# Engine hand-offs in the grouped main loop, a split first load, and the group and last-block epilogue spread over Pool and ACT

A Trainium2 kernel in Tile, reviewed for correctness before it was run.

## The reference

~~~python
import numpy as np
def setup_inputs():
    return {
        "x": np.random.randn(8192, 8192).astype(np.float32),
        "y": np.random.randn(8192, 8192).astype(np.float32),
    }
def reference(x: np.ndarray, y: np.ndarray) -> np.ndarray:
    x_norm = np.linalg.norm(x, axis=1, keepdims=True)
    y_norm = np.linalg.norm(y, axis=1, keepdims=True)
    return np.sum(x * y, axis=1) / (x_norm.squeeze() * y_norm.squeeze() + 1e-8)
import numpy as _np_drawn
_drawn = setup_inputs
def setup_inputs():
    _np_drawn.random.seed(166764961)
    return _drawn()
~~~

## The kernel before

This version passed the check below.

~~~python
from contextlib import ExitStack
import concourse.bass as bass
import concourse.tile as tile
from concourse import bass_utils, mybir
from concourse._compat import with_exitstack
FP32 = mybir.dt.float32
U8 = mybir.dt.uint8
ALU = mybir.AluOpType
ACTF = mybir.ActivationFunctionType
AX = mybir.AxisListType
EPS = 1e-8
XX, YY, XY = 0, 1, 2
def first_load_and_last_wait(nc):
    blocks = nc.m.functions[0].blocks
    body = next(b for b in blocks if any(i.opcode == "DMACopy" for i in b.instructions))
    load = next(i for i in body.instructions if i.opcode == "DMACopy")
    assert not load.sync_info.on_wait
    opening = blocks[0]
    head = list(opening.instructions)
    at = 1 + next(n for n, i in enumerate(head)
                  if i.opcode == "ISA" and i.engine == load.engine)
    body.instructions = [i for i in body.instructions if i.name != load.name]
    opening.instructions = head[:at] + [load] + head[at:]
    closing = blocks[-1]
    for b in blocks:
        waits = [i for i in b.instructions
                 if i.sync_info and any(
                     "stored" in (w.ant_name or "") for w in i.sync_info.on_wait)]
        if waits:
            b.instructions = [i for i in b.instructions if i.name not in {w.name for w in waits}]
            closing.instructions = waits + list(closing.instructions)
class Queue:
    def __init__(self, engine, sem):
        self.engine, self.sem, self.count, self.seen = engine, sem, 0, {}
    def wait(self, *marks):
        need = {}
        for sem, n in marks:
            if self.seen.get(id(sem), 0) < n:
                need[id(sem)] = (sem, max(n, need.get(id(sem), (sem, 0))[1]))
        for key, (sem, n) in need.items():
            self.engine.wait_ge(sem, n)
            self.seen[key] = n
    def done(self, ins):
        ins.then_inc(self.sem, 1)
        self.count += 1
        return self.sem, self.count
@with_exitstack
def kernel_body(
    ctx: ExitStack,
    tc: tile.TileContext,
    x: bass.AP,
    y: bass.AP,
    out: bass.AP,
):
    nc = tc.nc
    nc.at_finalize(first_load_and_last_wait)
    P = nc.NUM_PARTITIONS
    n_rows, K = x.shape
    nt = n_rows // P
    NB, SLOTS = 4, 3
    G = (nt - NB) // 2
    R = G // SLOTS
    SIDE, BANK, VJUNK = 4096, 512, 3072
    CUT = 2 * K - SIDE
    xg = x[0:G * 2 * P, :].rearrange("(r a p j) k -> r a p (j k)", a=SLOTS, p=P, j=2)
    yg = y[0:G * 2 * P, :].rearrange("(r a p j) k -> r a p (j k)", a=SLOTS, p=P, j=2)
    xv = x.rearrange("(t p) k -> t p k", p=P)
    yv = y.rearrange("(t p) k -> t p k", p=P)
    PIECES = [
        [("x", 8192, "A"), ("y", 8192, "A")],
        [("x", 8192, "A"), ("y", 8192, "A")],
        [("x", 8192, "A"), ("y", 4736, "A"), ("y", 3456, "A")],
        [("x", 3968, "A"), ("y", 3200, "A"), ("x", 2176, "A"), ("y", 640, "V"),
         ("y", 1024, "A"), ("y", 1280, "A"), ("x", 896, "A"), ("y", 896, "A"),
         ("x", 768, "A"), ("y", 384, "A"), ("y", 384, "A"), ("x", 384, "V"),
         ("y", 384, "A")],
    ]
    sb = ctx.enter_context(tc.tile_pool(name="sb", bufs=1))
    ps = ctx.enter_context(tc.tile_pool(name="ps", bufs=1, space=bass.MemoryType.PSUM))
    slots = [sb.tile([P, 2 * K], FP32, name=f"slot{s}") for s in range(SLOTS)]
    side = ps.tile([P, SIDE], FP32, name="side")
    junk = sb.tile([P, K], U8, name="junk")
    vjunk = sb.tile([P, VJUNK], U8, name="vjunk")
    gsum = sb.tile([P, 3, R, 2 * SLOTS], FP32, name="gsum")
    gnorm = sb.tile([P, 2, 2 * G], FP32, name="gnorm")
    gden = sb.tile([P, 2 * G], FP32, name="gden")
    part = sb.tile([P, 1], FP32, name="part")
    bsum = sb.tile([P, 3, NB], FP32, name="bsum")
    bnorm = sb.tile([P, 2, NB], FP32, name="bnorm")
    bden = sb.tile([P, NB], FP32, name="bden")
    base = sb.tile([P, 3], FP32, name="base")
    fin = sb.tile([P, 1], FP32, name="fin")
    ident = sb.tile([P, P], FP32, name="ident")
    dummy = sb.tile([P, 1], FP32, name="dummy")
    orow = sb.tile([G, P, 2], FP32, name="orow")
    dots = sb.tile([NB, P], FP32, name="dots")
    orl = sb.tile([NB, P], FP32, name="orl")
    def sem(name):
        return tc.alloc_semaphore(name)
    landed = [sem(f"landed{s}") for s in range(SLOTS)]
    for_act, for_dve = sem("for_act"), sem("for_dve")
    squared, x_squared, y_squared, partial, used = (
        sem(n) for n in ("squared", "x_squared", "y_squared", "partial", "used"))
    act, dve, pe, pool = (
        Queue(e, sem(n)) for e, n in (
            (nc.scalar, "act"), (nc.vector, "dve"), (nc.tensor, "pe"), (nc.gpsimd, "pool")))
    sp = Queue(nc.sync, None)
    def take(engine, s, n=1):
        engine.wait_ge(s, n).then_inc(s, -n)
    def square(src, acc, into=junk):
        return nc.scalar.activation(out=into, in_=src, func=ACTF.Square, accum_out=acc)
    def dot(a, b, acc, into, init=0.0):
        return nc.vector.tensor_tensor_reduce(
            out=into, in0=a, in1=b, scale=1.0, scalar=init, op0=ALU.mult, op1=ALU.add,
            accum_out=acc)
    def load(src, m):
        return nc.sync.dma_start(out=slots[m % SLOTS], in_=src).then_inc(landed[m % SLOTS], 16)
    again = [*landed, for_act, for_dve, squared, x_squared, y_squared, partial]
    class Piece:
        def __init__(self, b, n):
            self.which, self.w, self.engine = PIECES[b][n]
            before = [q for q in PIECES[b][:n] if q[0] == self.which]
            self.i, a = len(before), sum(q[1] for q in before)
            half = slots[b % SLOTS]
            xs, ys = half[:, a:a + self.w], half[:, K + a:K + a + self.w]
            self.x, self.src = xs, xs if self.which == "x" else ys
            self.dram = (xv if self.which == "x" else yv)[nt - NB + b, :, a:a + self.w]
            self.mark = (again.pop() if again and b == NB - 1 else sem(f"piece{b}_{n}"), 16)
    pieces = [[Piece(b, n) for n in range(len(PIECES[b]))] for b in range(NB)]
    with tc.tile_critical():
        load(xg[0, 0], 0)
        load(yg[0, 0], 1)
        load(xg[0, 1], 2)
        with nc.sync.Fori(0, R - 1) as r:
            for m in range(SLOTS, 3 * SLOTS):
                g, src = m // 2, (yg if m % 2 else xg)
                take(nc.sync, used)
                load(src[r + g // SLOTS, g % SLOTS], m)
        for m in range(2 * G - 3, 2 * G):
            sp.wait((used, m - 2 * G + SLOTS + 1))
            g, src = m // 2, (yg if m % 2 else xg)
            load(src[g // SLOTS, g % SLOTS], m)
        with nc.tensor.Fori(0, R):
            for m in range(2 * SLOTS):
                take(nc.tensor, landed[m % SLOTS], 16)
                nc.tensor.sem_inc(for_act, 1)
                nc.tensor.sem_inc(for_dve, 1)
        nc.scalar.memzero(dummy).then_inc(squared, 1)
        take(nc.scalar, squared)
        nc.scalar.sqrt(out=dummy, in_=dummy).then_inc(squared, 1)
        take(nc.scalar, squared)
        with nc.scalar.Fori(0, R) as r:
            for m in range(2 * SLOTS):
                s, q, c = slots[m % SLOTS], (YY if m % 2 else XX), m // 2 * 2
                take(nc.scalar, for_act)
                for j in range(2):
                    square(s[:, j * K:(j + 1) * K], gsum[:, q, r, c + j:c + j + 1]).then_inc(
                        squared, 1)
                    take(nc.scalar, squared)
                nc.scalar.sem_inc(y_squared if m % 2 else x_squared, 1)
        with nc.vector.Fori(0, R) as r:
            for a in range(SLOTS):
                xt, yt, c = slots[2 * a % SLOTS], slots[(2 * a + 1) % SLOTS], 2 * a
                take(nc.vector, for_dve)
                nc.vector.tensor_copy(out=side, in_=xt[:, CUT:])
                take(nc.vector, for_dve)
                take(nc.vector, x_squared)
                dot(xt[:, K:CUT], yt[:, K:CUT], part, xt[:, K:CUT]).then_inc(partial, 1)
                dot(xt[:, 0:K], yt[:, 0:K], gsum[:, XY, r, c:c + 1], xt[:, 0:K]).then_inc(
                    used, 1)
                take(nc.vector, partial)
                dot(side, yt[:, CUT:], gsum[:, XY, r, c + 1:c + 2], side, part).then_inc(
                    partial, 1)
                take(nc.vector, partial)
                take(nc.vector, y_squared)
                nc.vector.sem_inc(used, 1)
        pool.done(nc.gpsimd.memset(ident, 0.0))
        pool.wait((pool.sem, 1))
        identity = pool.done(nc.gpsimd.affine_select(
            out=ident, in_=ident, compare_op=ALU.not_equal, fill=1.0, base=0,
            pattern=[[-1, P]], channel_multiplier=1))
        class Ring:
            def __init__(self, tile_, queue):
                self.tile, self.queue, self.at, self.live = tile_, queue, 0, []
            def room(self, w):
                if self.at + w > self.tile.shape[-1]:
                    self.at = 0
                a, self.at = self.at, self.at + w
                old = [k for k in self.live if k[0] < a + w and k[1] > a]
                self.live = [k for k in self.live if k not in old] + [(a, a + w, None)]
                self.queue.wait(*[k[2] for k in old])
                return self.tile[:, a:a + w]
            def done(self, ins):
                a, b, _ = self.live.pop()
                mark = self.queue.done(ins)
                self.live.append((a, b, mark))
                return mark
        manys = {}
        for b in range(NB):
            ny = sum(1 for q in pieces[b] if q.which == "y")
            if ny > 1:
                m = max(len(pieces[b]) - ny, ny - 1 if b == NB - 1 else ny)
                parts = sb.tile([P, 3, m], FP32, name=f"parts{b}")
                manys[b] = parts, pool.done(nc.gpsimd.memset(parts, 0.0))
        ring = {"A": Ring(junk, act), "V": Ring(vjunk, dve)}
        def reciprocal(norm, den, squared, dotted):
            dve.wait(squared, dotted)
            m = dve.done(nc.vector.tensor_mul(out=den, in0=norm[:, 0], in1=norm[:, 1]))
            dve.wait(m)
            m = dve.done(nc.vector.tensor_scalar_add(out=den, in0=den, scalar1=EPS))
            dve.wait(m)
            return dve.done(nc.vector.reciprocal(out=den, in_=den))
        def flat(t):
            return t.rearrange("p q r c -> p q (r c)")
        def take_slot(b):
            if b < SLOTS:
                sp.wait((used, SLOTS + 1 + b))
            else:
                sp.wait(*freed[b - SLOTS])
        freed = {}
        stores = []
        last = NB - 1
        for b in range(NB):
            parts, m_zero = bsum[:, :, b:b + 1], None
            if b in manys:
                parts, m_zero = manys[b]
            take_slot(b)
            for p in pieces[b]:
                nc.sync.dma_start(out=p.src, in_=p.dram).then_inc(p.mark[0], 16)
            marks = []
            xmarks = []
            for n, p in enumerate(pieces[b]):
                chained = b == last and n == len(pieces[b]) - 1
                if not chained:
                    acc = parts[:, XX if p.which == "x" else YY, p.i:p.i + 1]
                    xy, init = parts[:, XY, p.i:p.i + 1], 0.0
                else:
                    dve.wait(*marks)
                    m_base = dve.done(nc.vector.tensor_reduce(
                        out=base, in_=parts, axis=AX.X, op=ALU.add))
                    acc, xy, init = fin, bsum[:, XY, b:b + 1], base[:, XY:XY + 1]
                zero = [m_zero] if m_zero else []
                if p.engine == "A":
                    act.wait(p.mark, *zero)
                    mk = ring["A"].done(square(p.src, acc, ring["A"].room(p.w)))
                else:
                    dve.wait(p.mark, *zero)
                    mk = ring["V"].done(dot(p.src, p.src, acc, ring["V"].room(p.w)))
                marks.append(mk)
                if p.which == "x":
                    xmarks.append((p.mark, mk))
                else:
                    over = p.w > VJUNK
                    dve.wait(p.mark, *zero, *[q[0] for q in xmarks],
                             *([q[1] for q in xmarks] if over else []),
                             *([m_base] if chained else []))
                    if over:
                        mk_dot = dve.done(dot(p.x, p.src, xy, p.x, init))
                    else:
                        mk_dot = ring["V"].done(
                            dot(p.x, p.src, xy, ring["V"].room(p.w), init))
                    marks.append(mk_dot)
                if chained:
                    m_fin, m_dot = mk, marks[-1]
                if b == last and n == 4:
                    act.wait(m_sum)
                    m_norm = act.done(nc.scalar.activation(
                        out=bnorm[:, :, 0:last], in_=bsum[:, 0:2, 0:last], func=ACTF.Sqrt))
                    m_den = reciprocal(bnorm[:, :, 0:last], bden[:, 0:last], m_norm, m_sum)
            if b in manys and b != last:
                dve.wait(*marks)
                m_sum = dve.done(nc.vector.tensor_reduce(
                    out=bsum[:, :, b:b + 1], in_=parts, axis=AX.X, op=ALU.add))
            freed[b] = marks
            if b == 0:
                act.wait(*[k for k in marks if k[0] is act.sem])
                m_norm = act.done(nc.scalar.activation(
                    out=gnorm, in_=flat(gsum)[:, 0:2], func=ACTF.Sqrt))
                m_g = reciprocal(gnorm, gden, m_norm, marks[-1])
                dve.wait(m_g)
                m_g = dve.done(nc.vector.tensor_mul(
                    out=gden, in0=flat(gsum)[:, XY], in1=gden))
                rows = []
                for j in range(2):
                    t = side[0:G, j * BANK:j * BANK + P]
                    pe.wait(identity, m_g)
                    mk = pe.done(nc.tensor.transpose(
                        out=t, in_=gden[:, j:2 * G:2], identity=ident))
                    dve.wait(mk)
                    rows.append(dve.done(nc.vector.tensor_copy(out=orow[:, :, j], in_=t)))
                stored = (sem("stored_groups"), 16)
            if b == 2:
                act.wait(*rows)
                nc.scalar.dma_start(
                    out=out[0:G * 2 * P].rearrange("(g q) -> g q", q=2 * P),
                    in_=orow.rearrange("g p j -> g (p j)")).then_inc(stored[0], 16)
        psl = [side[0:NB, j * BANK:j * BANK + P] for j in range(2, 4)]
        act.wait(m_base)
        m_xn = act.done(nc.scalar.activation(
            out=bnorm[:, 0, last:], in_=base[:, XX:XX + 1], func=ACTF.Sqrt))
        act.wait(m_fin)
        m_yn = act.done(nc.scalar.activation(
            out=bnorm[:, 1, last:], in_=fin, func=ACTF.Sqrt, bias=base[:, YY:YY + 1]))
        pe.wait(identity, m_dot)
        m_xy = pe.done(nc.tensor.transpose(out=psl[0], in_=bsum[:, XY, :], identity=ident))
        act.wait(m_xy)
        m_dots = act.done(nc.scalar.copy(out=dots, in_=psl[0]))
        dve.wait(m_xn, m_yn)
        mk = dve.done(nc.vector.tensor_scalar(
            out=bden[:, last:], in0=bnorm[:, 1, last:], scalar1=bnorm[:, 0, last:],
            scalar2=EPS, op0=ALU.mult, op1=ALU.add))
        dve.wait(mk)
        mk = dve.done(nc.vector.reciprocal(out=bden[:, last:], in_=bden[:, last:]))
        pe.wait(m_den, mk)
        mk = pe.done(nc.tensor.transpose(out=psl[1], in_=bden, identity=ident))
        dve.wait(mk, m_dots)
        mk = dve.done(nc.vector.tensor_mul(out=orl, in0=psl[1], in1=dots))
        sp.wait(mk)
        stored_last = (sem("stored_last"), 16)
        nc.sync.dma_start(
            out=out.rearrange("(t p) -> t p", p=P)[nt - NB:, :], in_=orl).then_inc(
                stored_last[0], 16)
        sp.wait(stored, stored_last)
_INS = ['x', 'y']
_OUTS = [((8192,), 'float32')]
def kernel(**inputs):
    import numpy as _np
    import concourse.bacc as _bacc
    import concourse.tile as _tile
    from concourse import mybir as _mybir
    from concourse.bass_utils import run_bass_kernel_spmd as _run
    nc = _bacc.Bacc("TRN2", target_bir_lowering=False, num_devices=1)
    arrays, args = {}, []
    for name in _INS:
        a = _np.ascontiguousarray(inputs[name])
        if a.dtype.kind in "iu":
            a = a.astype(_np.int64)
        arrays[f"in_{name}_dram"] = a
        args.append(nc.dram_tensor(f"in_{name}_dram", a.shape, _mybir.dt.from_np(a.dtype), kind="ExternalInput").ap())
    for i, (shape, dtype) in enumerate(_OUTS):
        dt = _mybir.dt.from_np(_np.dtype(dtype))
        args.append(nc.dram_tensor(f"out_{i}_dram", shape, dt, kind="ExternalOutput").ap())
    with _tile.TileContext(nc) as tc:
        kernel_body(tc, *args)
    r = _run(nc, [arrays], core_ids=[0])
    got = tuple(r.results[0][f"out_{i}_dram"] for i in range(len(_OUTS)))
    return got[0]
~~~

## The change

The change removes waits from the grouped loop. TensorE's sequencer becomes the single coordinator: ACT and DVE report to `x_done` and `y_done`, and TensorE releases the y tile and the y slot. The partial dot goes to its own column of `gpart`, so the three dots of a group no longer depend on each other, and Pool adds `gpart` in afterwards. The first load is split into 16 and 112 partitions, both issued from the opening block. The denominator products of the groups and of `bden[:, 0:last]` move to Pool and the PSUM evacuation of the group transposes moves to ACT, leaving DVE their reciprocals.

~~~diff
--- before.py
+++ after.py
@@ -12,16 +12,16 @@
 XX, YY, XY = 0, 1, 2
 def first_load_and_last_wait(nc):
     blocks = nc.m.functions[0].blocks
     body = next(b for b in blocks if any(i.opcode == "DMACopy" for i in b.instructions))
-    load = next(i for i in body.instructions if i.opcode == "DMACopy")
-    assert not load.sync_info.on_wait
+    loads = [i for i in body.instructions if i.opcode == "DMACopy"][:2]
+    assert not any(i.sync_info.on_wait for i in loads)
     opening = blocks[0]
     head = list(opening.instructions)
     at = 1 + next(n for n, i in enumerate(head)
-                  if i.opcode == "ISA" and i.engine == load.engine)
-    body.instructions = [i for i in body.instructions if i.name != load.name]
-    opening.instructions = head[:at] + [load] + head[at:]
+                  if i.opcode == "ISA" and i.engine == loads[0].engine)
+    body.instructions = [i for i in body.instructions if i.name not in {k.name for k in loads}]
+    opening.instructions = head[:at] + loads + head[at:]
     closing = blocks[-1]
     for b in blocks:
         waits = [i for i in b.instructions
                  if i.sync_info and any(
@@ -61,8 +61,9 @@
     G = (nt - NB) // 2
     R = G // SLOTS
     SIDE, BANK, VJUNK = 4096, 512, 3072
     CUT = 2 * K - SIDE
+    HEAD = 16
     xg = x[0:G * 2 * P, :].rearrange("(r a p j) k -> r a p (j k)", a=SLOTS, p=P, j=2)
     yg = y[0:G * 2 * P, :].rearrange("(r a p j) k -> r a p (j k)", a=SLOTS, p=P, j=2)
     xv = x.rearrange("(t p) k -> t p k", p=P)
     yv = y.rearrange("(t p) k -> t p k", p=P)
@@ -83,9 +84,9 @@
     vjunk = sb.tile([P, VJUNK], U8, name="vjunk")
     gsum = sb.tile([P, 3, R, 2 * SLOTS], FP32, name="gsum")
     gnorm = sb.tile([P, 2, 2 * G], FP32, name="gnorm")
     gden = sb.tile([P, 2 * G], FP32, name="gden")
-    part = sb.tile([P, 1], FP32, name="part")
+    gpart = sb.tile([P, R, SLOTS], FP32, name="gpart")
     bsum = sb.tile([P, 3, NB], FP32, name="bsum")
     bnorm = sb.tile([P, 2, NB], FP32, name="bnorm")
     bden = sb.tile([P, NB], FP32, name="bden")
     base = sb.tile([P, 3], FP32, name="base")
@@ -96,12 +97,13 @@
     dots = sb.tile([NB, P], FP32, name="dots")
     orl = sb.tile([NB, P], FP32, name="orl")
     def sem(name):
         return tc.alloc_semaphore(name)
+    first = sem("first")
     landed = [sem(f"landed{s}") for s in range(SLOTS)]
     for_act, for_dve = sem("for_act"), sem("for_dve")
-    squared, x_squared, y_squared, partial, used = (
-        sem(n) for n in ("squared", "x_squared", "y_squared", "partial", "used"))
+    squared, x_done, y_done, used = (
+        sem(n) for n in ("squared", "x_done", "y_done", "used"))
     act, dve, pe, pool = (
         Queue(e, sem(n)) for e, n in (
             (nc.scalar, "act"), (nc.vector, "dve"), (nc.tensor, "pe"), (nc.gpsimd, "pool")))
     sp = Queue(nc.sync, None)
@@ -114,9 +116,9 @@
             out=into, in0=a, in1=b, scale=1.0, scalar=init, op0=ALU.mult, op1=ALU.add,
             accum_out=acc)
     def load(src, m):
         return nc.sync.dma_start(out=slots[m % SLOTS], in_=src).then_inc(landed[m % SLOTS], 16)
-    again = [*landed, for_act, for_dve, squared, x_squared, y_squared, partial]
+    again = [*landed, for_act, for_dve, squared, x_done, y_done]
     class Piece:
         def __init__(self, b, n):
             self.which, self.w, self.engine = PIECES[b][n]
             before = [q for q in PIECES[b][:n] if q[0] == self.which]
@@ -127,9 +129,10 @@
             self.dram = (xv if self.which == "x" else yv)[nt - NB + b, :, a:a + self.w]
             self.mark = (again.pop() if again and b == NB - 1 else sem(f"piece{b}_{n}"), 16)
     pieces = [[Piece(b, n) for n in range(len(PIECES[b]))] for b in range(NB)]
     with tc.tile_critical():
-        load(xg[0, 0], 0)
+        nc.sync.dma_start(out=slots[0][0:HEAD], in_=xg[0, 0, 0:HEAD]).then_inc(first, 16)
+        nc.sync.dma_start(out=slots[0][HEAD:], in_=xg[0, 0, HEAD:]).then_inc(landed[0], 16)
         load(yg[0, 0], 1)
         load(xg[0, 1], 2)
         with nc.sync.Fori(0, R - 1) as r:
             for m in range(SLOTS, 3 * SLOTS):
@@ -139,42 +142,42 @@
         for m in range(2 * G - 3, 2 * G):
             sp.wait((used, m - 2 * G + SLOTS + 1))
             g, src = m // 2, (yg if m % 2 else xg)
             load(src[g // SLOTS, g % SLOTS], m)
+        nc.tensor.wait_ge(first, 16)
         with nc.tensor.Fori(0, R):
             for m in range(2 * SLOTS):
                 take(nc.tensor, landed[m % SLOTS], 16)
+                if m % 2:
+                    take(nc.tensor, x_done, 2)
                 nc.tensor.sem_inc(for_act, 1)
                 nc.tensor.sem_inc(for_dve, 1)
+                if m % 2:
+                    take(nc.tensor, y_done, 2)
+                    nc.tensor.sem_inc(used, 1)
         nc.scalar.memzero(dummy).then_inc(squared, 1)
         take(nc.scalar, squared)
         nc.scalar.sqrt(out=dummy, in_=dummy).then_inc(squared, 1)
         take(nc.scalar, squared)
         with nc.scalar.Fori(0, R) as r:
             for m in range(2 * SLOTS):
                 s, q, c = slots[m % SLOTS], (YY if m % 2 else XX), m // 2 * 2
                 take(nc.scalar, for_act)
-                for j in range(2):
-                    square(s[:, j * K:(j + 1) * K], gsum[:, q, r, c + j:c + j + 1]).then_inc(
-                        squared, 1)
-                    take(nc.scalar, squared)
-                nc.scalar.sem_inc(y_squared if m % 2 else x_squared, 1)
+                square(s[:, 0:K], gsum[:, q, r, c:c + 1]).then_inc(squared, 1)
+                take(nc.scalar, squared)
+                square(s[:, K:], gsum[:, q, r, c + 1:c + 2]).then_inc(
+                    y_done if m % 2 else x_done, 1)
         with nc.vector.Fori(0, R) as r:
             for a in range(SLOTS):
                 xt, yt, c = slots[2 * a % SLOTS], slots[(2 * a + 1) % SLOTS], 2 * a
                 take(nc.vector, for_dve)
-                nc.vector.tensor_copy(out=side, in_=xt[:, CUT:])
+                nc.vector.tensor_copy(out=side, in_=xt[:, CUT:]).then_inc(x_done, 1)
                 take(nc.vector, for_dve)
-                take(nc.vector, x_squared)
-                dot(xt[:, K:CUT], yt[:, K:CUT], part, xt[:, K:CUT]).then_inc(partial, 1)
+                dot(xt[:, K:CUT], yt[:, K:CUT], gpart[:, r, a:a + 1], xt[:, K:CUT])
                 dot(xt[:, 0:K], yt[:, 0:K], gsum[:, XY, r, c:c + 1], xt[:, 0:K]).then_inc(
                     used, 1)
-                take(nc.vector, partial)
-                dot(side, yt[:, CUT:], gsum[:, XY, r, c + 1:c + 2], side, part).then_inc(
-                    partial, 1)
-                take(nc.vector, partial)
-                take(nc.vector, y_squared)
-                nc.vector.sem_inc(used, 1)
+                dot(side, yt[:, CUT:], gsum[:, XY, r, c + 1:c + 2], side).then_inc(y_done, 1)
+        act.wait((used, 2 * SLOTS))
         pool.done(nc.gpsimd.memset(ident, 0.0))
         pool.wait((pool.sem, 1))
         identity = pool.done(nc.gpsimd.affine_select(
             out=ident, in_=ident, compare_op=ALU.not_equal, fill=1.0, base=0,
@@ -202,14 +205,15 @@
                 m = max(len(pieces[b]) - ny, ny - 1 if b == NB - 1 else ny)
                 parts = sb.tile([P, 3, m], FP32, name=f"parts{b}")
                 manys[b] = parts, pool.done(nc.gpsimd.memset(parts, 0.0))
         ring = {"A": Ring(junk, act), "V": Ring(vjunk, dve)}
-        def reciprocal(norm, den, squared, dotted):
-            dve.wait(squared, dotted)
-            m = dve.done(nc.vector.tensor_mul(out=den, in0=norm[:, 0], in1=norm[:, 1]))
-            dve.wait(m)
-            m = dve.done(nc.vector.tensor_scalar_add(out=den, in0=den, scalar1=EPS))
-            dve.wait(m)
+        def denominator(norm, den, *marks):
+            pool.wait(*marks)
+            m = pool.done(nc.gpsimd.tensor_mul(out=den, in0=norm[:, 0], in1=norm[:, 1]))
+            pool.wait(m)
+            return pool.done(nc.gpsimd.tensor_scalar_add(out=den, in0=den, scalar1=EPS))
+        def reciprocal(den, mark):
+            dve.wait(mark)
             return dve.done(nc.vector.reciprocal(out=den, in_=den))
         def flat(t):
             return t.rearrange("p q r c -> p q (r c)")
         def take_slot(b):
@@ -217,8 +221,9 @@
                 sp.wait((used, SLOTS + 1 + b))
             else:
                 sp.wait(*freed[b - SLOTS])
         freed = {}
+        act_late = []
         stores = []
         last = NB - 1
         for b in range(NB):
             parts, m_zero = bsum[:, :, b:b + 1], None
@@ -265,9 +270,11 @@
                 if b == last and n == 4:
                     act.wait(m_sum)
                     m_norm = act.done(nc.scalar.activation(
                         out=bnorm[:, :, 0:last], in_=bsum[:, 0:2, 0:last], func=ACTF.Sqrt))
-                    m_den = reciprocal(bnorm[:, :, 0:last], bden[:, 0:last], m_norm, m_sum)
+                    m_den = denominator(bnorm[:, :, 0:last], bden[:, 0:last], m_norm)
+                if b == last and n == 6:
+                    m_den = reciprocal(bden[:, 0:last], m_den)
             if b in manys and b != last:
                 dve.wait(*marks)
                 m_sum = dve.done(nc.vector.tensor_reduce(
                     out=bsum[:, :, b:b + 1], in_=parts, axis=AX.X, op=ALU.add))
@@ -275,22 +282,29 @@
             if b == 0:
                 act.wait(*[k for k in marks if k[0] is act.sem])
                 m_norm = act.done(nc.scalar.activation(
                     out=gnorm, in_=flat(gsum)[:, 0:2], func=ACTF.Sqrt))
-                m_g = reciprocal(gnorm, gden, m_norm, marks[-1])
-                dve.wait(m_g)
-                m_g = dve.done(nc.vector.tensor_mul(
+                m_g = denominator(gnorm, gden, m_norm)
+                odd = gsum[:, XY].rearrange("p r (a j) -> p r a j", j=2)[:, :, :, 1]
+                pool.wait(marks[-1])
+                m_odd = pool.done(nc.gpsimd.tensor_add(out=odd, in0=odd, in1=gpart))
+            if b == 1:
+                m_g = reciprocal(gden, m_g)
+                pool.wait(m_g, m_odd)
+                m_g = pool.done(nc.gpsimd.tensor_mul(
                     out=gden, in0=flat(gsum)[:, XY], in1=gden))
                 rows = []
                 for j in range(2):
                     t = side[0:G, j * BANK:j * BANK + P]
                     pe.wait(identity, m_g)
                     mk = pe.done(nc.tensor.transpose(
                         out=t, in_=gden[:, j:2 * G:2], identity=ident))
-                    dve.wait(mk)
-                    rows.append(dve.done(nc.vector.tensor_copy(out=orow[:, :, j], in_=t)))
+                    act_late.append((t, mk, orow[:, :, j]))
                 stored = (sem("stored_groups"), 16)
             if b == 2:
+                for t, mk, into in act_late:
+                    act.wait(mk)
+                    rows.append(act.done(nc.scalar.copy(out=into, in_=t)))
                 act.wait(*rows)
                 nc.scalar.dma_start(
                     out=out[0:G * 2 * P].rearrange("(g q) -> g q", q=2 * P),
                     in_=orow.rearrange("g p j -> g (p j)")).then_inc(stored[0], 16)
~~~

## The check

The check is the build for the chip, then a run in the instruction-level simulator with its race detector on. The run must end, and the outputs must be finite and agree with the reference within bounds. The ways it can end:

A. it passes
B. a data race: two accesses to the same memory (SBUF, PSUM or DRAM) that nothing orders, a PSUM bank conflict among them
C. a semaphore race: a wait that different increments can meet, or an increment or clear that is not ordered with a wait and can change what the wait sees
D. deadlock or hang: instructions wait on each other for ever, whether the build finds the cycle, the simulator stops, or the run times out
E. NaN or inf turns up in an output or on the way
F. wrong values: finite, but they differ from the reference by more than the check allows
G. a read of memory that was never written or still holds another tile's data, or an access out of bounds
H. the build refuses the kernel: no space, an operand or instruction that the hardware rules do not allow, or a check of the builder such as low-precision accumulation
I. the chip stops the program with an error

## The review, before the run

Sizes: nt = 64, G = 30, R = 10, so there are 60 half-group loads. SP does 54 `take(used)` and then plain waits.

**Loop semaphores.**
- `for_act` and `for_dve` never exceed 1. TensorE raises them for y only after `take(nc.tensor, x_done, 2)`, and for the next x only after `take(nc.tensor, y_done, 2)`.
- `x_done` gets exactly two increments per group: ACT's second square and DVE's `tensor_copy`. `y_done` also gets two: ACT's second square and the third dot. Each wait needs both, and no third can arrive before the take. Both end at 0.
- `used` now has two writers. The second dot raises it for x. TensorE raises it for y after `y_done`, which the later third dot feeds. The next x increment follows TensorE's `for_dve`. The increments are therefore totally ordered.
- `act.wait((used, 2 * SLOTS))`: while SP decrements, `used` is at most 3, because only three loads run ahead. It reaches 60 − 54 = 6 only when everything is done. ACT gets there after load 59, which SP issued after its last decrement, so no decrement races this wait.

**Buffers in the loop.**
- `side`: copy, `x_done`, TensorE, `for_dve`, then the third dot. The next copy follows `y_done`. Safe.
- `junk`: the two squares of a tile are separated by `take(nc.scalar, squared)`, and tiles by TensorE. The tail's first use is covered by the wait for 6.
- x slot: ACT's reads precede the second `for_dve`, so in-place dots cannot overwrite unread x. Dot 1 has no increment and relies on DVE finishing in order before dot 2's `used`. The earlier version already released the slot this way.
- The dots touch `xt[:, K:CUT]`, `xt[:, 0:K]` and `side`, with separate accumulators. Dropping `partial` leaves no read after write.
- y slot: freed only after both readers. No cycle appears, since x(g+1) already sits in the third slot.

**First load.** Partitions 0:16 raise `first` and 16:128 raise `landed[0]`. TensorE waits for `first` before its loop and for `landed[0]` inside it. The hook's `[:2]` takes exactly these two DMAs, which have no waits. Each row is 64 KiB, as before.

**Reused semaphores.** `again` has eight entries, all back at 0. SP passes `used` ≥ 6 at b = 2 before the last block's loads, so every earlier take is ordered before the new increments.

**Epilogue.**
- `gpart` has 10 × 3 cells, all written. `odd` is [P, 10, 3] with steps 6 and 2, picking column c + 1, which is the second row of the pair and matches `K:CUT` plus `CUT:`.
- Pool waits for `m_norm` and `marks[-1]` before the add, and for the reciprocal and `m_odd` before the multiply. Same-engine waits are present.
- `gden`: Pool, DVE, Pool, TensorE, each step by a mark.
- Transposes go to banks 0 and 1. TensorE itself took `y_done`, so the last dot on `side` is finished. ACT waits for each transpose and reads one bank while TensorE may write the other. `psl` uses banks 2 and 3.
- `bden[:, 0:last]`: ACT square root at n = 4, Pool, DVE reciprocal at n = 6, then `pe.wait(m_den, mk)`. ACT waits on nothing later from DVE before `m_base`, which it waits for after issuing all its pieces, so there is no loop of waits.
- Pool touches SBUF only; ACT evacuates PSUM in fp32.

**Space.** Slots and junk take 203 KiB. The small tiles add about 4.4 KiB with 32-byte padding, about 207.4 of roughly 208 KiB. `gpart` costs about 96 bytes over `part`. Tight, but it should fit.

**Numerics.** The only change is that the 4096-element partial sum is added at the end instead of seeding the third dot. That is harmless in fp32.

**Least trust:** `used`, with two incrementing engines, a decrementing SP and a new ACT waiter. A detector that does not credit in-order DVE completion would object there, but the earlier version leaned on the same order.

A 0.86, B 0.04, C 0.04, D 0.01, E 0.005, F 0.01, G 0.005, H 0.025, I 0.005.

Forecast: A.

## The result

The version passed the check. It also gave the right result on a Trainium2 chip.

## An earlier try

An earlier version of this change failed with a data race:

~~~text
RaceCondition: Single-core race (core 0)
READ(side_64) without proper synchronization with prior op WRITE(side_64) which is DVE instruction #1, but this READ is only synchronized with DVE instructions through #0.
Prior Instruction I-191 : DVE TensorCopy out=[dt.float32@side_64_set:[[4096, 128], [1, 4096]]] in=[dt.float32@slot0_61_set+12288:[[16384, 128], [1, 4096]]] 
Current Instruction I-195 : DVE TENSOR_TENSOR_REDUCE out=[dt.float32@side_64_set:[[4096, 128], [1, 4096]], dt.float32@gsum_67_set:R[DVE_tmp_548][[180, 128], [1, 1]]] in=[dt.float32@side_64_set:[[4096, 128], [1, 4096]], dt.float32@slot1_62_set+12288:[[16384, 128], [1, 4096]], 0, 1] isa_opcode=174 verify=True op_name=TENSOR_TENSOR_REDUCE rd1_en=True subdim=0 shape=CustomDveShape.TTSS imm2=0.0 row=1 perf_max=0 stateful=False 
~~~

From that version to this one:

~~~diff
--- before.py
+++ after.py
@@ -101,8 +101,8 @@
     first = sem("first")
     landed = [sem(f"landed{s}") for s in range(SLOTS)]
     for_act, for_dve = sem("for_act"), sem("for_dve")
-    squared, x_squared, y_squared, dotted, used = (
-        sem(n) for n in ("squared", "x_squared", "y_squared", "dotted", "used"))
+    squared, x_done, y_done, used = (
+        sem(n) for n in ("squared", "x_done", "y_done", "used"))
     act, dve, pe, pool = (
         Queue(e, sem(n)) for e, n in (
             (nc.scalar, "act"), (nc.vector, "dve"), (nc.tensor, "pe"), (nc.gpsimd, "pool")))
@@ -117,7 +117,7 @@
             accum_out=acc)
     def load(src, m):
         return nc.sync.dma_start(out=slots[m % SLOTS], in_=src).then_inc(landed[m % SLOTS], 16)
-    again = [*landed, for_act, for_dve, squared, x_squared, y_squared, dotted]
+    again = [*landed, for_act, for_dve, squared, x_done, y_done]
     class Piece:
         def __init__(self, b, n):
             self.which, self.w, self.engine = PIECES[b][n]
@@ -148,12 +148,11 @@
             for m in range(2 * SLOTS):
                 take(nc.tensor, landed[m % SLOTS], 16)
                 if m % 2:
-                    take(nc.tensor, x_squared)
+                    take(nc.tensor, x_done, 2)
                 nc.tensor.sem_inc(for_act, 1)
                 nc.tensor.sem_inc(for_dve, 1)
                 if m % 2:
-                    take(nc.tensor, dotted)
-                    take(nc.tensor, y_squared)
+                    take(nc.tensor, y_done, 2)
                     nc.tensor.sem_inc(used, 1)
         nc.scalar.memzero(dummy).then_inc(squared, 1)
         take(nc.scalar, squared)
@@ -166,17 +165,18 @@
                 square(s[:, 0:K], gsum[:, q, r, c:c + 1]).then_inc(squared, 1)
                 take(nc.scalar, squared)
                 square(s[:, K:], gsum[:, q, r, c + 1:c + 2]).then_inc(
-                    y_squared if m % 2 else x_squared, 1)
+                    y_done if m % 2 else x_done, 1)
         with nc.vector.Fori(0, R) as r:
             for a in range(SLOTS):
                 xt, yt, c = slots[2 * a % SLOTS], slots[(2 * a + 1) % SLOTS], 2 * a
                 take(nc.vector, for_dve)
-                nc.vector.tensor_copy(out=side, in_=xt[:, CUT:])
+                nc.vector.tensor_copy(out=side, in_=xt[:, CUT:]).then_inc(x_done, 1)
                 take(nc.vector, for_dve)
                 dot(xt[:, K:CUT], yt[:, K:CUT], gpart[:, r, a:a + 1], xt[:, K:CUT])
                 dot(xt[:, 0:K], yt[:, 0:K], gsum[:, XY, r, c:c + 1], xt[:, 0:K]).then_inc(
                     used, 1)
-                dot(side, yt[:, CUT:], gsum[:, XY, r, c + 1:c + 2], side).then_inc(dotted, 1)
+                dot(side, yt[:, CUT:], gsum[:, XY, r, c + 1:c + 2], side).then_inc(y_done, 1)
+        act.wait((used, 2 * SLOTS))
         pool.done(nc.gpsimd.memset(ident, 0.0))
         pool.wait((pool.sem, 1))
         identity = pool.done(nc.gpsimd.affine_select(
~~~

## Why

**`side`, copy to third dot.** This is where the earlier try failed. The tool names the write as a DVE `TensorCopy` from `slot0` and the read as the dot on `side` and `slot1`. That pair of slots occurs only at `a = 0`.

In that try the copy carried no increment. The second `take(nc.vector, for_dve)` then rested on the y load and on ACT, through `x_squared`. The first dot had no increment, and the second dot's `used` is taken by SP. So between the copy and the third dot DVE waited on nothing raised at or after its own copy.

The version before the change had such a wait by the way. `take(nc.vector, partial)` waited on the first dot, a DVE instruction later than the copy. Removing `partial` took that cover away too.

This version closes the gap with `nc.vector.tensor_copy(out=side, in_=xt[:, CUT:]).then_inc(x_done, 1)` and `take(nc.tensor, x_done, 2)`. TensorE raises the y tile's `for_dve` only after both increments, so the third dot follows the finished copy.

**`side`, third dot to next copy.** The third dot raises `y_done`. TensorE takes two of it before it raises `for_dve` for the next x tile. The same take puts the last dot before TensorE's transposes into `side`.

**Counts.** Each group adds exactly two to `x_done`: ACT's second square and the copy. It adds two to `y_done`: ACT's second square and the third dot. A take of 1 would be met by either party and would leave one over for the next group (not run).

**x slot.** The dots write in place over `xt`. ACT's reads are finished because `x_done` includes its second square, and `take(nc.scalar, squared)` covers the first. The first dot has no increment. SP reloads the slot on the second dot's `used`, and the pass shows that the check accepts this later DVE increment as cover.

**`used`.** Three loads run ahead of SP's 54 takes, so `used` is at most 3 while SP still decrements. The 60 increments leave 6 at the end. ACT reaches `act.wait((used, 2 * SLOTS))` after the load of tile 59 has landed, so after the last decrement.

That wait orders the last square's write to `junk` before the tail's first write there. The first `ring["A"].room(p.w)` finds `live` empty and waits for nothing. The load of block 0's first piece waits only for `used` at 4, which is 58 tiles. Without the line, no semaphore would order the two writes; whether the detector would report it is not run.

**First load.** The two parts have separate semaphores, and `nc.tensor.wait_ge(first, 16)` stands before TensorE's loop. Had both raised `landed[0]`, 32 would arrive against a take of 16, and a mixture of both transfers could meet it (not run). The Trainium skill, page "DMA: Bandwidth & Descriptors", asks for one semaphore per transfer in flight for this reason.

**Epilogue.** `odd` selects column `c + 1` of each pair, the row whose first part is in `gpart`. Pool adds after `marks[-1]`, a DVE mark later than every loop dot. The product waits for `m_g` and `m_odd`. Left out, the add would lose the `K:CUT` part of every second row and give wrong values (not run).

**Not settled.** The repair changed the copy's increment, merged the DVE and ACT reports and added the ACT wait in one step. The message names the copy as the write left unordered; no run separates the parts of the repair. What the move of work to Pool and ACT gains in time is not shown.

## On a chip

The version gave the right result on a Trainium2 chip, which supports the simulator's pass but does not show that every relative timing of the engines was met. Whether the earlier try would have gone wrong there is not run: the Trainium skill, page "VectorE: DVE Perf Modes", measures stale same-engine reads between consecutive instructions and says one intervening Vector instruction removes them, and two dots stood between the copy and the read.

## The review in hindsight

The forecast was right. The step that decided it is "`side`: copy, `x_done`, TensorE, `for_dve`, then the third dot." It follows the write to its reader through semaphores, across two engines, and does not rest on DVE's program order. That chain is exactly what the earlier try lacked.

The count of `used`, at most 3 before the last decrement and 6 at the end, also holds and closes the doubt about ACT's new wait.

One sentence is too wide: "Dropping `partial` leaves no read after write." It is true among the three dots. The old `take(nc.vector, partial)` also ordered the copy into `side` before the third dot, and that read after write remains. The old loop shows it: the take stands between the copy and the read and waits on a DVE instruction later than the copy. The review was saved by having checked `side` separately.

It gave least trust to `used` and to the first dot without an increment. The pass shows that order is accepted. The place where a near neighbour of this code failed was `side`, which the review settled in one bullet without marking it as delicate.

## What to carry to other kernels

Before a semaphore is removed, list every earlier instruction its wait covered, not only the one that raised it; here a wait for one dot also covered the copy issued before that dot. A write and a later read on the same VectorE need a semaphore path that comes back to that engine, or an explicit drain between them: the detector refuses program order alone, and the Trainium skill, page "VectorE: DVE Perf Modes", reports stale reads from it. When two engines report into one semaphore in no fixed order and one wait stands for both, the wait must ask for the full count of a round, and the next round's increments must be unable to start before both reports of this round are in.
